# A change to a kernel

A Trainium2 kernel in Tile. Each change is traced through the code before it is run; then its result is given, and at the end why.

## The inputs

From the reference program:

~~~python
D_MODEL = 1024
BATCH = 1
SEQ = 512
DEPTH = 2
MIX_A = D_MODEL // 2
RET_HEADS = 4
RET_HEAD_DIM = (D_MODEL - MIX_A) // RET_HEADS
RET_WIDTH = RET_HEADS * RET_HEAD_DIM
IN_COLS = 2 * MIX_A + 4 * RET_WIDTH
CONV_WIDTH = 31
RET_CHUNK = 128
ROPE_BASE = 10000.0
S5_GROUP = 16
S5_GROUPS = D_MODEL // S5_GROUP
S5_STATE = 64
D_FF = 4 * D_MODEL
N_EVEN = (DEPTH + 1) // 2
N_ODD = DEPTH // 2
EPS = 1e-6
kernel_name = "hybrid_conv_retention_s5_adaln_encoder"
_drawn_inputs = setup_inputs
def setup_inputs(seed: int = 0) -> dict:
    key = jax.random.key(seed)
    ks = jax.random.split(key, 32)
    f32 = jnp.float32
    def nrm(k, shape, scale):
        return jax.random.normal(k, shape, f32) * scale
    P, G, Cg = S5_STATE, S5_GROUPS, S5_GROUP
    return {
        "x": nrm(ks[0], (BATCH, SEQ, D_MODEL), 1.0),
        "c": nrm(ks[1], (BATCH, D_MODEL), 1.0),
        "norm_g": 1.0 + nrm(ks[2], (DEPTH, 2, D_MODEL), 0.05),
        "ada_w": nrm(ks[3], (DEPTH, D_MODEL, 6 * D_MODEL), 0.5 * D_MODEL ** -0.5),
        "ada_b": nrm(ks[4], (DEPTH, 6 * D_MODEL), 0.02),
        "w_in": nrm(ks[5], (N_EVEN, D_MODEL, IN_COLS), D_MODEL ** -0.5),
        "conv_w": nrm(ks[6], (N_EVEN, CONV_WIDTH, MIX_A), CONV_WIDTH ** -0.5),
        "conv_b": nrm(ks[7], (N_EVEN, MIX_A), 0.02),
        "cln_g": 1.0 + nrm(ks[8], (N_EVEN, MIX_A), 0.05),
        "cln_b": nrm(ks[9], (N_EVEN, MIX_A), 0.02),
        "w_out": nrm(ks[10], (N_EVEN, MIX_A + RET_WIDTH, D_MODEL), (MIX_A + RET_WIDTH) ** -0.5),
        "s5_lam_re": -0.5 + nrm(ks[11], (N_ODD, 2, G, P), 0.01),
        "s5_lam_im": math.pi * jnp.arange(P, dtype=f32) + nrm(ks[12], (N_ODD, 2, G, P), 0.01),
        "s5_log_step": jax.random.uniform(ks[13], (N_ODD, 2, G), f32,
                                          math.log(1e-3), math.log(1e-1)),
        "s5_b_re": nrm(ks[14], (N_ODD, 2, G, P, Cg), (2 * Cg) ** -0.5),
        "s5_b_im": nrm(ks[15], (N_ODD, 2, G, P, Cg), (2 * Cg) ** -0.5),
        "s5_c_re": nrm(ks[16], (N_ODD, 2, G, Cg, P), 0.5),
        "s5_c_im": nrm(ks[17], (N_ODD, 2, G, Cg, P), 0.5),
        "s5_d": nrm(ks[18], (N_ODD, D_MODEL), 1.0),
        "w_glu_a": nrm(ks[19], (N_ODD, D_MODEL, D_MODEL), D_MODEL ** -0.5),
        "w_glu_b": nrm(ks[20], (N_ODD, D_MODEL, D_MODEL), D_MODEL ** -0.5),
        "w_fc1": nrm(ks[21], (DEPTH, D_MODEL, D_FF), D_MODEL ** -0.5),
        "w_fc2": nrm(ks[22], (DEPTH, D_FF, D_MODEL), D_FF ** -0.5),
        "norm_f": 1.0 + nrm(ks[23], (D_MODEL,), 0.05),
    }
def setup_inputs(seed=0):
    import zlib
    import numpy as np
    out = dict(_drawn_inputs(seed))
    spreads = {}
    factors = {'conv_b': 8.0,
     'cln_g': 7.474,
     'cln_b': 27.933,
     's5_lam_re': 200.0,
     's5_lam_im': 27.128,
     's5_log_step': 37.392,
     's5_b_re': 37.008,
     's5_b_im': 36.624,
     's5_c_re': 35.352,
     's5_c_im': 36.2}
    for name, (base, spread) in spreads.items():
        noise = np.random.default_rng([zlib.crc32(name.encode()), seed]).standard_normal(out[name].shape)
        drawn = base * np.exp(spread * noise) if base else spread * noise
        out[name] = jnp.asarray(drawn.astype(out[name].dtype))
    for name, factor in factors.items():
        out[name] = (out[name] * factor).astype(out[name].dtype)
    return out
~~~

## The kernel

This version passes the check below. Parts that the changes do not touch are left out, as marked.

~~~python
import math
import numpy as np
import concourse.bacc as bacc
import concourse.bass as bass
import concourse.tile as tile
from concourse import mybir
from contextlib import ExitStack
from concourse.bass_utils import run_bass_kernel_spmd as _run
F32 = mybir.dt.float32
F32R = mybir.dt.float32r
I32 = mybir.dt.int32
AF = mybir.ActivationFunctionType
ALU = mybir.AluOpType
MUL, ADD, SUB = ALU.mult, ALU.add, ALU.subtract
P = 128
S = 512
D = 1024
NT = D // P
FF = 4096
HEADS = 4
TAPS = 31
G = 64
L = 8
NK = S // L
EPS = 1e-6
def _units(w):
    k, m = w.shape
    v = w.reshape(k // 1024, 8, P, m // P, P)
    return np.ascontiguousarray(v.transpose(3, 0, 2, 1, 4)).reshape(m // P, k // 1024, P, 1024)
# ... lines 30 to 48 left out
def _layout(i):
# ... lines 50 to 78 left out
    o["bt"] = np.tile(bt.transpose(1, 0, 2, 3), (1, 8, 1, 1))
# ... lines 80 to 84 left out
def _fit(fn, lo, hi, deg):
    x = np.cos(np.pi * (np.arange(400) + 0.5) / 400) * (hi - lo) / 2 + (hi + lo) / 2
    return np.polynomial.Chebyshev.fit(x, fn(x), deg, domain=[lo, hi]).convert(
        kind=np.polynomial.Polynomial).coef
class Kern:
    def __init__(self, tc, a):
        self.tc, self.nc, self.a = tc, tc.nc, a
        self.bg = []
        self.debt = 0.0
        self.fill = []
        self.pin = False
        self.stack = ExitStack()
    def step(self, us):
        self.debt += us
        while self.debt > 0 and self.bg:
            try:
                c = next(self.bg[0])
                self.debt -= c
                self.spent = getattr(self, 'spent', 0) + c
            except StopIteration:
                self.bg.pop(0)
        if not self.bg:
            self.debt = 0.0
    def drain(self, until=None):
        while self.bg and (until is None or until in self.bg):
            self.step(1.0)
    def psum(self):
        return self.pp.tile([P, 512], F32, name="ps", tag="ps")
    def work(self, shape=(P, 512), dt=F32):
        return self.wk.tile(list(shape), dt, name="wk", tag="wk")
    def mm(self, out, lhsT, rhs, start=True, stop=True, **kw):
        i = self.nc.tensor.matmul(out, lhsT=lhsT, rhs=rhs, start=start, stop=stop, **kw)
        if self.pin:
            self.tc.keep_in_program_order(i)
        return i
    def load(self, out, src):
        self.tc.keep_in_program_order(self.nc.sync.dma_start(out, src))
    def load_unit(self, src):
        raw = self.raw.tile([P, 1024], F32, name="raw", tag="raw")
        self.load(raw, src)
        return raw
    def split_unit(self, raw):
        nc = self.nc
        hi = self.wh.tile([P, 1024], F32R, name="wh", tag="wh")
        lo = self.wl.tile([P, 1024], F32R, name="wl", tag="wl")
        nc.scalar.copy(hi, raw)
        nc.vector.tensor_tensor(lo, raw, hi.bitcast(F32), SUB)
        return hi, lo
    def unit(self, src):
        return self.split_unit(self.load_unit(src))
    def mm3(self, ps, w, k, x, first, last):
        hi, lo = w[0][:, k * P:(k + 1) * P], w[1][:, k * P:(k + 1) * P]
        self.mm(ps, hi, x[0], first, False)
        self.mm(ps, hi, x[1], False, False)
        self.mm(ps, lo, x[0], False, last)
    def gemm(self, srcs, xs, done, group=1, korder=range(8), pace=0.0):
# ... lines 141 to 143 left out
        while m < len(srcs):
            g = gs[min(gi, len(gs) - 1)]
            gi += 1
            part = srcs[m:m + g]
            ws = [self.unit(s) for s in part]
            pss = [self.psum() for _ in part]
            ks = list(korder)
            for n, k in enumerate(ks):
                for w, ps in zip(ws, pss):
                    self.mm3(ps, w, k, xs[k], n == 0, n == len(ks) - 1)
            for j, ps in enumerate(pss):
# ... lines 155 to 157 left out
    def split(self, src, dst=None, tag=("hh", "hl")):
        nc = self.nc
        hi = self.hp.tile([P, 512], F32R, name=tag[0], tag=tag[0])
        lo = self.hp.tile([P, 512], F32R, name=tag[1], tag=tag[1])
        nc.scalar.copy(hi, src)
        nc.vector.tensor_tensor(lo, src, hi.bitcast(F32), SUB)
        return hi, lo
    def col_sums(self, ps, col, tiles):
        for b in range(4):
            for n, t in enumerate(tiles):
                self.mm(ps[:, col + b:col + b + 1], t[:, b * P:(b + 1) * P], self.one,
                        n == 0, n == len(tiles) - 1)
    def rsqrt(self, ps, n, scale):
        nc = self.nc
        v = self.sm.tile([P, 16], F32, name="rv", tag="rv")[:, :n]
        r = self.sm.tile([P, 16], F32, name="rr", tag="rr")[:, :n]
        t = self.sm.tile([P, 16], F32, name="rt", tag="rt")[:, :n]
# ... lines 175 to 182 left out
    def bcast(self, ps, v):
        for b in range(4):
            self.mm(ps[:, b * P:(b + 1) * P], v[:, b:b + 1].broadcast_to([P, P]), self.ident)
    def add_sq(self, i, t):
        nc = self.nc
        if i == 0:
            self.ssq = self.acc.tile([P, 512], F32, name="ssq", tag="ssq")
            nc.scalar.activation(self.ssq, t, AF.Square)
        else:
            sq = self.work()
            nc.scalar.activation(sq, t, AF.Square)
            nc.vector.tensor_tensor(self.ssq, self.ssq, sq, ADD)
    def rstd(self):
        fill, self.fill = self.fill, []
        done = []
        if fill:
            done.append(self.ada_mm(fill[0]))
        ps = self.psum()
        self.col_sums(ps, 0, [self.ssq])
        r = self.rsqrt(ps, 4, 1.0 / D)
        if fill:
            done.append(self.ada_mm(fill[1]))
        pb = self.psum()
        self.bcast(pb, r)
        for d in done:
            self.ada_end(*d)
        return pb
    def norm_tile(self, i, pb, gs, sh, f32=False):
        nc = self.nc
        t = self.work()
        nc.vector.scalar_tensor_tensor(t, self.x[i], gs[:, i:i + 1], pb, MUL, MUL)
        if f32:
            h = self.work()
            nc.scalar.activation(h, t, AF.Identity, bias=sh[:, i:i + 1])
            return h
        hi = self.hp.tile([P, 512], F32R, name="hh", tag="hh")
        lo = self.hp.tile([P, 512], F32R, name="hl", tag="hl")
        nc.scalar.activation(hi, t, AF.Identity, bias=sh[:, i:i + 1])
        nc.vector.scalar_tensor_tensor(lo, t, sh[:, i:i + 1], hi.bitcast(F32), ADD, SUB)
        return hi, lo
    def ada_load(self, l, n):
        return [self.load_unit(self.a["adn"][l, n, h]) for h in range(2)]
    def ada_mm(self, blk):
        l, n, raws = blk
        ps = self.psum()
        for h in range(2):
            for g in range(4):
                self.mm(ps[32 * g:32 * g + 32, 0:256], self.cT[:, 4 * h + g:4 * h + g + 1].broadcast_to([P, 32]),
                        raws[h][:, g * 256:(g + 1) * 256], h == 0, h == 1, tile_position=(0, 32 * g))
        row = self.sm.tile([P, 256], F32, name="adr", tag="adr", bufs=3)
        self.nc.scalar.copy(row, ps[:, 0:256])
        return l, n, ps, row
    def ada_end(self, l, n, ps, row):
        nc = self.nc
        for j in range(2):
            self.mm(ps[:, j:j + 1], row[:, j * P:(j + 1) * P], self.sel)
        q = l * 48 + 2 * n
        i = nc.vector.tensor_tensor(self.mod[:, q:q + 2], ps[:, 0:2], self.adab[:, q:q + 2], ADD)
        if self.pin:
            self.tc.keep_in_program_order(i)
        w, c = n // 4, 2 * (n % 4)
        if w in (1, 4):
            c += (2 * l + (w == 4)) * NT
            nc.vector.scalar_tensor_tensor(self.gs[:, c:c + 2], self.mod[:, q:q + 2], 1.0,
                                           self.ng[:, c:c + 2], ADD, MUL)
    def ada(self, blk):
        self.ada_end(*self.ada_mm(blk))
    def ada_bg(self, l, ns):
        for n in ns:
            blk = (l, n, self.ada_load(l, n))
            yield 0.0
            self.ada(blk)
            yield 0.2
    def ada_fill(self, l, n):
        self.fill = [(l, n + i, self.ada_load(l, n + i)) for i in range(2)]
    def modc(self, l, w):
        return self.mod[:, l * 48 + w * 8:l * 48 + w * 8 + 8]
    def gsc(self, l, w):
        return self.gs[:, (2 * l + w) * NT:(2 * l + w + 1) * NT]
    def mixer0(self):
        nc, tc, a = self.nc, self.tc, self.a
        with tc.tile_pool(name="mx", bufs=1) as mx:
            cvw = mx.tile([P, 4 * TAPS], F32, name="cvw")
            cvp = mx.tile([P, 12], F32, name="cvp")
# ... lines 267 to 271 left out
            def ld(n):
                return [(0, n, self.ada_load(0, n)), (0, n + 4, self.ada_load(0, n + 4))]
            cur = ld(0)
            pb = self.rstd()
            hs = []
            for n in range(4):
                for blk in cur:
                    self.ada(blk)
                for i in (2 * n, 2 * n + 1):
                    hs.append(self.norm_tile(i, pb, self.gsc(0, 0), self.modc(0, 0)))
                if n == 0:
                    ws = [self.unit(s) for s in order[:4]]
                    pss = [self.psum() for _ in ws]
                if n < 3:
                    cur = ld(n + 1)
                for k in (2 * n, 2 * n + 1):
                    for w, ps in zip(ws, pss):
                        self.mm3(ps, w, k, hs[k], k == 0, k == 7)
            del cur
            self.load(cvw, a["cvw"])
            self.load(cvp, a["cvp"])
            mx2 = self.stack.enter_context(tc.tile_pool(name="mx2", bufs=1))
            rope = mx2.tile([P, 2, S], F32, name="rope")
            acc = [None] * 4
            sig = {}
            def conv(i, ap):
                ac = mx.tile([P, S], F32, name=f"cacc{i}", tag=f"cacc{i}")
                acc[i] = ac
                nc.scalar.activation(ac, ap[:, 0:S], AF.Identity, bias=cvp[:, i:i + 1],
                                     scale=cvw[:, i * TAPS:i * TAPS + 1])
                for t in range(1, TAPS):
                    nc.vector.scalar_tensor_tensor(ac, ap[:, t:t + S], cvw[:, i * TAPS + t:i * TAPS + t + 1],
                                                   ac, MUL, ADD)
                    yield 0.66
            def av_done(m, ps):
                i = m // 2
                if m % 2 == 0:
                    sg = self.work()
                    nc.scalar.activation(sg, ps, AF.Sigmoid)
                    sig[i] = sg
                    return
                ap = mx.tile([P, S + 30], F32, name="apad", tag="apad", bufs=2)
                nc.gpsimd.memset(ap[:, 0:15], 0.0)
                nc.gpsimd.memset(ap[:, S + 15:S + 30], 0.0)
                nc.vector.tensor_tensor(ap[:, 15:S + 15], ps, sig[i], MUL)
                self.bg.append(conv(i, ap))
            self.bg2 = self.ada_bg(0, list(range(8, 22)))
            def bg2():
                next(self.bg2, None)
            for m, ps in enumerate(pss):
                av_done(m, ps)
            self.gemm(order[4:], hs, lambda m, ps: (av_done(m + 4, ps), bg2()), pace=3.2)
            self.load(rope, a["k_rope"])
            qk = {}
            def rope_done(which):
                def f(m, ps):
                    t1 = self.work()
                    t2 = self.work()
                    sw = self.work()
                    nc.scalar.copy(sw[0:64], ps[64:128])
                    nc.scalar.copy(sw[64:128], ps[0:64])
                    nc.vector.tensor_tensor(t1, ps, rope[:, 0, :], MUL)
                    nc.vector.tensor_tensor(t2, sw, rope[:, 1, :], MUL)
                    r = mx2.tile([P, S], F32, name=f"{which}{m}", tag=f"{which}{m}")
                    nc.vector.tensor_tensor(r, t1, t2, ADD)
                    qk[which, m] = r
                    bg2()
                return f
            self.gemm([a["w_qk"][i, 0] for i in range(4)], hs, rope_done("q"), pace=2.6)
            self.gemm([a["w_qk"][4 + i, 0] for i in range(4)], hs, rope_done("k"), pace=2.6)
            vps = [self.psum() for _ in range(4)]
            for u in range(4):
                hi, lo = self.unit(a["w_v"][u])
                for kk in range(2):
                    k = 2 * u + kk
                    for t in range(4):
                        hh, hl = hs[k][0][:, t * P:(t + 1) * P], hs[k][1][:, t * P:(t + 1) * P]
                        wh, wl = hi[:, kk * 512:(kk + 1) * 512], lo[:, kk * 512:(kk + 1) * 512]
                        self.mm(vps[t], hh, wh, k == 0, False)
                        self.mm(vps[t], hh, wl, False, False)
                        self.mm(vps[t], hl, wh, False, k == 7)
                self.step(3.8)
                bg2()
            vt = []
            for t in range(4):
                v = mx2.tile([P, S], F32, name=f"v{t}", tag=f"v{t}")
                nc.scalar.copy(v, vps[t])
                vt.append(v)
            gt = {}
            def g_done(m, ps):
                sg = self.work()
                nc.scalar.activation(sg, ps, AF.Sigmoid)
                g = mx2.tile([P, S], F32, name=f"g{m}", tag=f"g{m}")
                nc.vector.tensor_tensor(g, ps, sg, MUL)
                gt[m] = g
            def load_dec(h):
                dec = mx2.tile([P, 896], F32, name="dec", tag="dec", bufs=3)
                self.load(dec, a["k_dec"][:, h, :])
                return dec
            decs = [load_dec(0), load_dec(1)]
# ... lines 372 to 374 left out
            def scores(h):
                pm[h] = []
                dec = decs.pop(0)
                if h < 2:
                    decs.append(load_dec(h + 2))
                for j in range(4):
                    ps = self.psum()
                    self.mm(ps, qk["k", h][:, j * P:(j + 1) * P], qk["q", h])
                    t = mx2.tile([P, S], F32, name="pm", tag="pm", bufs=6)
                    nc.vector.tensor_tensor(t, ps, dec[:, (3 - j) * P:(3 - j) * P + S], MUL)
                    pm[h].append(t)
            def values(h):
                rp = self.psum()
                for j in range(4):
                    self.mm(rp, vt[j][:, h * P:(h + 1) * P], pm[h][j], j == 0, j == 3)
                sq = self.work()
                nc.scalar.activation(sq, rp, AF.Square)
                nc.vector.tensor_tensor(gt[h], rp, gt[h], MUL)
                self.col_sums(stat, 4 * h, [sq])
            def gate_unit(m):
                self.gemm([a["w_g"][m, 0]], hs, lambda _, ps: g_done(m, ps), pace=2.0)
            as_ = []
            def ln_mean():
                pm_ = self.psum()
                for i in range(4):
                    self.mm(pm_, self.mean.broadcast_to([P, P]), acc[i], i == 0, i == 3)
                sqs = []
                for i in range(4):
                    nc.vector.tensor_tensor(acc[i], acc[i], pm_, SUB)
                    self.add_sq(i, acc[i])
            def ln_norm():
                ps = self.psum()
                self.col_sums(ps, 0, [self.ssq])
                r = self.rsqrt(ps, 4, 1.0 / 512)
                pb = self.psum()
                self.bcast(pb, r)
                for i in range(4):
                    nc.vector.scalar_tensor_tensor(acc[i], acc[i], cvp[:, 4 + i:5 + i], pb, MUL, MUL)
                    sg = self.work()
                    nc.scalar.activation(sg, acc[i], AF.Sigmoid, bias=cvp[:, 8 + i:9 + i])
                    nc.vector.scalar_tensor_tensor(acc[i], acc[i], cvp[:, 8 + i:9 + i], sg, ADD, MUL)
                    as_.append(self.split(acc[i]))
            scores(0)
            for h in range(HEADS):
# ... lines 419 to 431 left out
            for h in range(HEADS):
                pb = self.psum()
                self.bcast(pb, r[:, 4 * h:4 * h + 4])
                nc.vector.tensor_tensor(gt[h], gt[h], pb, MUL)
                rs.append(self.split(gt[h]))
            gate = self.modc(0, 2)
            def o_done(m, ps):
                xn = self.xp.tile([P, S], F32, name="x", tag="x")
                nc.vector.scalar_tensor_tensor(
                    xn.rearrange("p (j k) -> p k j", j=L), ps.rearrange("p (k j) -> p k j", j=L),
                    gate[:, m:m + 1], self.x[m].rearrange("p (k j) -> p k j", j=L), MUL, ADD)
                self.x[m] = xn
                self.add_sq(m, xn)
                bg2()
                if m == 4:
                    for _ in self.bg2:
                        pass
                    self.ada_fill(0, 22)
            self.gemm([a["w_out"][m, 0] for m in range(8)], as_ + rs, o_done, group=[4, 1])
            self.stack.pop_all().close()
    def mlp(self, l, pace=0.0, each=lambda n: None):
        nc, a = self.nc, self.a
        pb = self.rstd()
        hs = [self.norm_tile(i, pb, self.gsc(l, 1), self.modc(l, 3)) for i in range(8)]
        gate = self.modc(l, 5)
        for q in range(4):
            fs = []
            def f_done(m, ps):
                r = self.work()
                nc.scalar.activation(r, ps, AF.Relu)
                f = self.work()
                nc.scalar.activation(f, r, AF.Square)
                hi = self.fp.tile([P, 512], F32R, name="fh", tag="fh")
                lo = self.fp.tile([P, 512], F32R, name="fl", tag="fl")
                nc.scalar.copy(hi, f)
                nc.vector.tensor_tensor(lo, f, hi.bitcast(F32), SUB)
                fs.append((hi, lo))
                each(16 * q + m)
            self.gemm([a[f"fc1_{l}"][q * 8 + m, 0] for m in range(8)], hs, f_done,
                      group=[4, 1] if q == 0 else 1, pace=pace)
            def o_done(m, ps):
                nc.vector.scalar_tensor_tensor(self.x[m], ps, gate[:, m:m + 1], self.x[m], MUL, ADD)
                if q == 3:
                    self.add_sq(m, self.x[m])
                each(16 * q + 8 + m)
                if q == 3 and m == 5 and l == 0:
                    self.ada_fill(1, 10)
            self.gemm([a[f"fc2_{l}"][m, q] for m in range(8)], fs, o_done, pace=pace)
    def ops(self):
        V = self.nc.vector
        cost = [0.0]
        def charge(o):
            n = 1
            for d in o.shape[1:]:
                n *= d
            cost[0] += 0.07 + n / 960.0
        def take():
            c, cost[0] = cost[0], 0.0
            return c
        def tt(o, x, y, op=MUL):
            V.tensor_tensor(o, x, y, op)
            charge(o)
        def ts(o, x, s1, s2=None, op0=MUL, op1=None):
            V.tensor_scalar(o, x, s1, s2, op0, op1 if op1 is not None else (ADD if s2 is not None else ALU.bypass))
            charge(o)
        def stt(o, x, s, y, op0, op1):
            V.scalar_tensor_tensor(o, x, s, y, op0, op1)
            charge(o)
        def cp(o, x):
            V.tensor_copy(o, x)
            charge(o)
        def cmul(orr, oi, ar, ai, br, bi, t1, t2):
            tt(t1, ar, br)
            tt(t2, ai, bi)
            tt(orr, t1, t2, SUB)
            tt(t1, ar, bi)
            tt(t2, ai, br)
            tt(oi, t1, t2, ADD)
        return tt, ts, stt, cp, cmul, take
    def s5_powers(self, w1, w2, fr, fi, wo):
        nc, tc, a = self.nc, self.tc, self.a
        V = nc.vector
        tt, ts, stt, cp, cmul, take = self.ops()
        cnt = [0]
        def small():
            cnt[0] += 1
            return pa.tile([P, G], F32, name=f"s{cnt[0]}", tag=f"s{cnt[0]}")
        def wide():
            return pa.tile([P, 512], F32, name="wd", tag="wd", bufs=4)
        with tc.tile_pool(name="pa", bufs=1) as pa:
            t1, t2, t3, t4, t5 = (small() for _ in range(5))
            lr, li, dt, ph = small(), small(), small(), small()
            sgn = pa.tile([P, 1], F32, name="sgn")
            ki = pa.tile([P, G], I32, name="ki")
# ... lines 526 to 531 left out
            MAGIC = 12582912.0
# ... lines 533 to 565 left out
            def parts(v, bits):
                res = []
                for _ in range(3):
                    e = math.floor(math.log2(abs(v)))
                    q = 2.0 ** (e - bits + 1)
                    p = math.floor(v / q) * q
                    res.append(p)
                    v -= p
                return res + [v]
# ... lines 575 to 581 left out
            tt(t1, ph, ph)
            z = lambda y: np.sqrt(np.maximum(y, 0))
            hi2 = (math.pi * 1.0005) ** 2
            scoef = _fit(lambda y: np.sinc(z(y) / np.pi), 0.0, hi2, 8)
            ccoef = _fit(lambda y: np.cos(z(y)), 0.0, hi2, 9)
            for o, cf in ((si, scoef), (co, ccoef)):
                n = len(cf) - 1
# ... lines 589 to 596 left out
            pr = pa.tile([P, 9, G], F32, name="pr")
            pi = pa.tile([P, 9, G], F32, name="pi")
# ... lines 599 to 631 left out
            def unit(r, i):
                tt(t1, r, r)
                tt(t2, i, i)
                tt(t1, t1, t2, ADD)
                ts(t1, t1, -0.5, 1.5, MUL, ADD)
                tt(r, r, t1)
                tt(i, i, t1)
            def square(r, i):
                tt(t1, r, r)
                tt(t2, i, i)
                stt(i, i, 2.0, r, MUL, MUL)
                tt(r, t1, t2, SUB)
# ... lines 644 to 654 left out
            lo_r = pa.tile([P, G, 8], F32, name="lor")
            lo_i = pa.tile([P, G, 8], F32, name="loi")
            up_r = pa.tile([P, G, 8], F32, name="upr")
            up_i = pa.tile([P, G, 8], F32, name="upi")
# ... lines 659 to 682 left out
            for src in (fpr, fpi):
                t = wide().rearrange("p (g m) -> p g m", m=8)
                cp(t[0:64], src[0:64].rearrange("p m g -> p g m")[:, :, ::-1])
                cp(t[64:128], src[64:128].rearrange("p m g -> p g m"))
                win.append(t)
                yield take()
            for r in range(2):
# ... lines 690 to 699 left out
            B = 8
            for b in range(G // B):
                gsl = slice(b * B, (b + 1) * B)
                tb = [wide(), wide()]
                v4 = lambda t: t.rearrange("p (g u l) -> p g u l", g=B, u=8)
                ur = up_r[:, gsl].rearrange("p g (u o) -> p g u o", o=1).broadcast_to([P, B, 8, 8])
                ui = up_i[:, gsl].rearrange("p g (u o) -> p g u o", o=1).broadcast_to([P, B, 8, 8])
# ... lines 707 to 712 left out
    def s5_matrices(self, pl):
        nc, tc, a = self.nc, self.tc, self.a
        tt, ts, stt, cp, cmul, take = self.ops()
        def put(o, i):
            tc.keep_in_program_order(nc.gpsimd.dma_start(o, i))
        w1 = pl.tile([P, 512], F32, name="w1")
        w2 = pl.tile([P, 512], F32, name="w2")
        fri = pl.tile([P, 2, G], F32, name="fri")
        wori = pl.tile([P, 2, G, 8], F32, name="wori")
# ... lines 722 to 724 left out
        B = 8
        with tc.tile_pool(name="pb", bufs=1) as pb_:
            def tl(n, shape, bufs=2):
                return pb_.tile([P] + shape, F32, name=n, tag=n, bufs=bufs)
            def load(h):
                gh = slice(h * 4, h * 4 + 4)
                pb = tl("pb", [2, 512])
                bt = tl("bt", [2, 512])
                for r in range(2):
                    put(pb[:, r, :], self.d_pw[r:r + 1, :, gh, :].rearrange(
                        "o j g q -> j o (g q)").broadcast_to([8, 16, 512]))
                put(bt, a["bt"][h])
                return pb, bt
            def load_bc(b):
                bc = tl("bc", [4, B, 16])
                dk = pb_.tile([16, B, 16], F32, name="dk", tag="dk", bufs=2)
                put(bc.rearrange("p r g c -> p r (g c)"), a["bc"][b])
                put(dk.rearrange("p g c -> p (g c)"), a["dsk"][b])
                return bc, dk
            def windows(q):
                gq = slice(q * 16, (q + 1) * 16)
                kr = self.d_kr[4 * q:4 * q + 4].rearrange("b (g d c) q -> d c (b g) q", g=4, d=2)
                dt_ = self.d_t[:, gq].rearrange("(j c) g q -> j c g q", j=L)
                def join():
                    put(self.d_kk[:, gq, 0:112], kr[1, :, :, 0:112])
                    put(self.d_kk[:, gq, 112:240], kr[0])
                def row(j):
                    return lambda: put(dt_[j], self.d_kk[:, gq, (7 - j) * 16:(7 - j) * 16 + P])
                return [lambda: None, lambda: None, join, lambda: None] + [row(j) for j in range(L)]
            def next_late():
                if late:
                    late.pop(0)()
            late = []
            bc_next = load_bc(0)
            nxt = load(0)
            yield 2.0
            for b in range(G // B):
# ... lines 762 to 776 left out
                for s in range(2):
# ... lines 778 to 780 left out
                    e = tl("eb", [4, 2, P])
                    v4 = lambda t: t.rearrange("p (g i c) -> p g i c", g=4, i=8)
                    ve = lambda t: t.rearrange("p g (i c) -> p g i c", i=8)
                    crb = bc[:, 0, hg].rearrange("p g (o c) -> p g o c", o=1).broadcast_to([P, 4, 8, 16])
                    cib = bc[:, 1, hg].rearrange("p g (o c) -> p g o c", o=1).broadcast_to([P, 4, 8, 16])
                    wrb = wo[0][:, gh].rearrange("p g (i o) -> p g i o", o=1).broadcast_to([P, 4, 8, 16])
                    wib = wo[1][:, gh].rearrange("p g (i o) -> p g i o", o=1).broadcast_to([P, 4, 8, 16])
                    g2 = lambda t: t.rearrange("p (g q) -> p g q", g=4)
                    tt(v4(w1), crb, wrb)
                    tt(v4(w2), cib, wib)
# ... lines 791 to 794 left out
                    tt(v4(w2), cib, wrb)
                    stt(e[:, :, 1], g2(w1), -1.0, g2(w2), MUL, SUB)
                    yield take()
                    put(self.d_e[:, gh], e)
                    next_late()
                    ps = self.psum()
                    for n in range(4):
                        o = ps[32 * n:32 * n + 32, 0:P]
                        at = dict(tile_position=(0, 32 * n))
                        for r in range(2):
                            nc.tensor.matmul(o, lhsT=bp[r][:, s * 4 + n, :], rhs=e[:, n, r, :], start=r == 0,
                                             stop=False, **at)
                        o = ps[32 * n:32 * n + 16, 0:16]
                        for r in range(2):
                            nc.tensor.matmul(o, lhsT=bp[r][:, s * 4 + n, 16:32], rhs=e[:, n, r, 112:128], start=False,
                                             stop=False, **at)
                        nc.tensor.matmul(o, lhsT=self.ident[0:16, 0:16], rhs=dk[:, s * 4 + n, :], start=False,
                                         stop=True, **at)
                    kk = tl("kk", [P])
                    nc.scalar.copy(kk, ps[:, 0:P])
                    put(self.d_kr[b * 2 + s], kk)
                    pb, bt = nxt
                    h = b * 2 + s + 1
                    nxt = load(h) if h < 16 else None
                    next_late()
                    wi = tl("eb", [4, 2, P])
                    tt(w1, pb[:, 0], bt[:, 0])
                    tt(w2, pb[:, 1], bt[:, 1])
                    yield take()
                    tt(wi[:, :, 0], g2(w1), g2(w2), SUB)
                    tt(w1, pb[:, 0], bt[:, 1])
                    yield take()
                    tt(w2, pb[:, 1], bt[:, 0])
                    tt(wi[:, :, 1], g2(w1), g2(w2), ADD)
                    put(self.d_wi[:, gh], wi)
                    next_late()
                    yield take()
                if b % 2:
                    late += windows(b // 2)
            for f in late:
                f()
                yield 1.0
    def s5(self):
        nc, tc, a = self.nc, self.tc, self.a
        B = 8
        N = B * 66
        tiles = dict(bufs=1, reuse_waits="tile")
        def pin(i):
            return tc.keep_in_program_order(i)
        def tt(*args):
            pin(nc.vector.tensor_tensor(*args))
        with tc.tile_pool(name="s5", **tiles) as sp:
            mats = {}
            def load(b, *names):
                if b > 7:
                    return
                gsl = slice(b * B, (b + 1) * B)
                for n in names:
                    shape, src = {"wi": ([P, B, 2, P], self.d_wi[:, gsl]), "cs": ([P, 2, B * NK], self.d_tab[b]),
                                  "tt": ([P, B, P], self.d_t[:, gsl]), "e": ([P, B, 2, P], self.d_e[:, gsl])}[n]
                    t = sp.tile(shape, F32, name=n, tag=n, bufs=2)
                    self.load(t, src)
                    mats[n, b] = t
            load(0, "wi", "cs", "tt")
            load(1, "wi")
            load(0, "e")
            srcs = []
            for m in range(8):
                srcs += [a["w_gb"][m, 0], a["w_ga"][m, 0]]
            U = 4
            raws = [self.load_unit(s) for s in srcs[:U]]
            sr = sp.tile([P, 2, B, 66], F32, name="sr")
            nc.gpsimd.memset(sr, 0.0)
            dcys = []
            for n in range(2):
                d = sp.tile([P, B, 66], F32, name=f"dcy{n}")
                nc.gpsimd.memset(d, 0.0)
                dcys.append(d)
            def decays(b):
                d = dcys[b % 2]
                m = self.m8[:, b * B:(b + 1) * B].rearrange("p (g o) -> p g o", o=1)
                pin(nc.scalar.copy(d[0:64, :, 1:66], m[0:64].broadcast_to([64, B, 65])))
                pin(nc.scalar.copy(d[64:128, :, 0:65], m[64:128].broadcast_to([64, B, 65])))
            def turn(out, src):
                n = src.shape[0]
                i = nc.tensor.transpose(out, src, self.ident[0:n, 0:n])
                if self.pin:
                    pin(i)
            hs, us, mid_u = [], [], {}
            def turn_u(i):
                ps = self.psum()
                for j in range(4):
                    turn(ps[:, j * P:(j + 1) * P], hs[i][:, j * P:(j + 1) * P])
                t = sp.tile([64, B, 4, 2, 16], F32, name="tu", tag="tu")
                for q in range(2):
                    pin(nc.scalar.copy(t[:, :, :, q], ps[64 * q:64 * q + 64].rearrange("p (j g c) -> p g j c", g=B, j=4)))
                mid_u[i] = t.rearrange("p g j q c -> p g (j q c)")
            def turn_u2(i):
                t = mid_u.pop(i)
                ps = self.psum()
                for g in range(B):
                    turn(ps[:, g * NK:(g + 1) * NK], t[:, g])
                u = self.hp.tile([P, B, NK], F32, name="hl", tag="hl")
                pin(nc.scalar.copy(u, ps.rearrange("p (g k) -> p g k", g=B)))
                us.append(u)
            pb = self.rstd()
            for i in range(8):
                t = self.work()
                nc.vector.scalar_tensor_tensor(t, self.x[i], self.gsc(1, 0)[:, i:i + 1], pb, MUL, MUL)
                h = self.hp.tile([P, 512], F32, name="hh", tag="hh")
                nc.scalar.activation(h, t, AF.Identity, bias=self.modc(1, 0)[:, i:i + 1])
                hs.append(h)
                if i == 1:
                    ws = [self.split_unit(r) for r in raws]
                    adas = [(1, n, self.ada_load(1, n)) for n in (12, 13, 14)]
                if i == 4:
                    decays(0)
            load(1, "cs")
            for i in range(2):
                turn_u(i)
                turn_u2(i)
            p3 = lambda q: q.rearrange("p (g k) -> p g k", g=B)
            def inputs(b):
                wi = mats.pop(("wi", b))
                sps = [self.psum(), self.psum()]
                for r in range(2):
                    for g in range(B):
                        for h in (slice(0, 64), slice(64, P)):
                            self.mm(sps[r][h, g * NK:(g + 1) * NK], wi[:, g, r, h], us[b][:, g, :],
                                    tile_position=(0, h.start))
                return sps
            def scan(b, sps, mid):
                cs = mats.pop(("cs", b)).rearrange("p r (g k) -> p r g k", g=B)
                cc, ss = cs[:, 0], cs[:, 1]
                for r in range(2):
                    w1, w2 = self.work(), self.work()
                    tt(p3(w1), p3(sps[r]), cc, MUL)
                    tt(p3(w2), p3(sps[1 - r]), ss, MUL)
                    tt(sr[:, r, :, 1:65], p3(w1), p3(w2), ADD if r == 0 else SUB)
                xs = []
                dl = dcys[b % 2].rearrange("p g k -> p (g k)")
                for r in range(2):
                    xt = sp.tile([P, 2 + N], F32, name="xt", tag=f"xt{r}", bufs=1)
                    fl = sr[:, r].rearrange("p g k -> p (g k)")
                    pin(nc.vector.tensor_tensor_scan(xt[0:64, 2:N + 2], dl[0:64], fl[0:64], 0.0, MUL, ADD))
                    pin(nc.vector.tensor_tensor_scan(xt[64:128, 0:N][:, ::-1], dl[64:128][:, ::-1],
                                                     fl[64:128][:, ::-1], 0.0, MUL, ADD))
                    xs.append(xt[:, 2:N + 2].rearrange("p (g k) -> p g k", g=B)[:, :, 0:64])
                mid()
                hx = []
                for r in range(2):
                    w1, w2 = self.work(), self.work()
                    tt(p3(w1), xs[r], cc, MUL)
                    tt(p3(w2), xs[1 - r], ss, MUL)
                    o = sp.tile([P, B, NK], F32, name="hx", tag=f"hx{r}", bufs=1)
                    tt(o, p3(w1), p3(w2), SUB if r == 0 else ADD)
                    hx.append(o)
                return hx
            zs, yt = [], {}
            def outputs(b, hx):
                t, e = mats.pop(("tt", b)), mats.pop(("e", b))
                yp = self.psum()
                for n in range(4):
                    for x, w in ((us[b], t), (hx[0], e[:, :, 0]), (hx[1], e[:, :, 1])):
                        for half in range(2):
                            g = 4 * half + n
                            self.mm(yp[64 * half:64 * half + 64, n * P:(n + 1) * P], x[:, g, :], w[:, g, :],
                                    x is us[b], x is hx[1], tile_position=(0, 64 * half))
                zy = sp.tile([64, L, 2, 4, 16], F32, name="zy", tag="zy")
                for q in range(2):
                    pin(nc.scalar.activation(zy[:, :, q].rearrange("p i g c -> p g i c"),
                                             yp[64 * q:64 * q + 64].rearrange("p (g i c) -> p g i c", g=4, i=L),
                                             AF.Gelu_apprx_tanh))
                yt[b] = zy.rearrange("p i q g c -> p i (q g c)")
            def turn_z(b):
                zy = yt.pop(b)
                ps = self.psum()
                for i in range(L):
                    turn(ps[:, i * NK:(i + 1) * NK], zy[:, i])
                hi = self.hp.tile([P, 512], F32R, name="hh", tag="hh")
                pin(nc.scalar.copy(hi, ps))
                zs.append((hi, ps))
            def low(b):
                hi, ps = zs[b]
                lo = self.hp.tile([P, 512], F32R, name="hl", tag="hl")
                tt(lo, ps, hi.bitcast(F32), SUB)
                zs[b] = (hi, lo)
            gate = self.modc(1, 2)
            keep = {}
            def done(n, ps):
                m = n // 2
                if n % 2 == 0:
                    sg = self.work()
                    nc.scalar.activation(sg, ps, AF.Sigmoid)
                    keep[m] = sg
                    return
                t = self.work()
                nc.vector.tensor_tensor(t, ps, keep.pop(m), MUL)
                nc.vector.scalar_tensor_tensor(self.x[m], t, gate[:, m:m + 1], self.x[m], MUL, ADD)
                self.add_sq(m, self.x[m])
            pss = []
            def glu(b, ws, pss):
                for w, ps in zip(ws, pss):
                    self.mm3(ps, w, b, zs[b], b == 0, b == 7)
            sps = inputs(0)
            self.pin = True
            load(2, "wi")
            load(1, "tt", "e")
            for b in range(8):
                cur = sps
                if b + 2 < 8:
                    turn_u(b + 2)
                if b >= 1:
                    turn_z(b - 1)
                if b == 0:
                    adas = [self.ada_mm(blk) for blk in adas]
                if b == 1:
                    for m in adas:
                        self.ada_end(*m)
                    del adas
                hx = scan(b, cur, lambda: b >= 1 and low(b - 1))
                if b + 1 < 8:
                    decays(b + 1)
                    sps = inputs(b + 1)
                load(b + 3, "wi")
                load(b + 2, "cs")
                if b >= 1:
                    load(b + 1, "tt", "e")
                if b + 2 < 8:
                    turn_u2(b + 2)
                if b == 4:
                    raws = [self.load_unit(s) for s in srcs[U:U + 3]]
                if b >= 1:
                    if not pss:
                        pss = [self.psum() for _ in ws]
                    glu(b - 1, ws, pss)
                outputs(b, hx)
            self.pin = False
            turn_z(7)
            low(7)
        self.pin = False
        self.bg.append(self.ada_bg(1, list(range(15, 22))))
        with tc.tile_pool(name="wx", **tiles) as wx:
            w2, p2 = [], []
            for n, raw in enumerate(raws):
                hi = wx.tile([P, 1024], F32R, name=f"wxh{n}")
                lo = wx.tile([P, 1024], F32R, name=f"wxl{n}")
                nc.scalar.copy(hi, raw)
                nc.vector.tensor_tensor(lo, raw, hi.bitcast(F32), SUB)
                w2.append((hi, lo))
            p2 = [self.psum() for _ in w2]
            for b in range(7):
                glu(b, w2, p2)
            glu(7, ws, pss)
            glu(7, w2, p2)
            for n, ps in enumerate(pss + p2):
                done(n, ps)
            k = U + len(w2)
            self.gemm(srcs[k:14], zs, lambda n, ps: done(n + k, ps), pace=0.25)
            self.drain()
            self.ada_fill(1, 22)
            self.gemm(srcs[14:], zs, lambda n, ps: done(n + 14, ps))
    def run(self, out):
        nc, tc, a = self.nc, self.tc, self.a
        PS, DR = bass.MemoryType.PSUM, bass.MemoryType.DRAM
        with tc.tile_pool(name="cst", bufs=1) as cst, \
                tc.tile_pool(name="xp", bufs=10) as self.xp, \
                tc.tile_pool(name="hp", bufs=8) as self.hp, \
                tc.tile_pool(name="raw", bufs=7) as self.raw, \
                tc.tile_pool(name="wh", bufs=4) as self.wh, \
                tc.tile_pool(name="wl", bufs=4) as self.wl, \
                tc.tile_pool(name="wk", bufs=8) as self.wk, \
                tc.tile_pool(name="acc", bufs=1) as self.acc, \
                tc.tile_pool(name="sm", bufs=2) as self.sm, \
                tc.tile_pool(name="dr", bufs=1, space=DR) as dr, \
                tc.tile_pool(name="pp", bufs=8, space=PS) as self.pp:
            def ct(name, shape):
                return cst.tile(shape, F32, name=name)
            self.one = ct("one", [P, 1])
            self.sel = ct("sel", [P, 1])
            self.mean = ct("mean", [P, 1])
            nc.gpsimd.memset(self.mean, 1.0 / 512)
            nc.gpsimd.memset(self.one, 1.0)
            nc.gpsimd.memset(self.sel, 0.0)
            for g in range(4):
                nc.gpsimd.memset(self.sel[32 * g:32 * g + 1], 1.0)
            self.cT = ct("cT", [P, NT])
            cs = ct("cs", [P, NT])
            nc.sync.dma_start(self.cT, a["cT"])
            nc.scalar.activation(cs, self.cT, AF.Sigmoid)
            nc.vector.tensor_tensor(self.cT, self.cT, cs, MUL)
            self.x = []
            for i in range(8):
                x = self.xp.tile([P, S], F32, name="x", tag="x")
                nc.sync.dma_start(x, a["x"][i])
                self.x.append(x)
            self.ident = ct("ident", [P, P])
            self.ng = ct("ng", [P, 32])
            self.nf = ct("nf", [P, NT])
            self.adab = ct("adab", [P, 96])
            self.mod = ct("mod", [P, 96])
            self.gs = ct("gs", [P, 32])
            self.m8 = ct("m8", [P, G])
            nc.sync.dma_start(self.ident, a["k_id"])
            nc.sync.dma_start(self.ng, a["ng"])
            nc.sync.dma_start(self.adab, a["adab"])
            nc.sync.dma_start(self.nf, a["nf"])
            self.d_tab = dr.tile([8, P, 2, 512], F32, name="d_tab")
            self.d_pw = dr.tile([2, 8, G, P], F32, name="d_pw")
            self.d_e = dr.tile([P, G, 2, P], F32, name="d_e")
            self.d_wi = dr.tile([P, G, 2, P], F32, name="d_wi")
            self.d_kr = dr.tile([16, P, P], F32, name="d_kr")
            self.d_t = dr.tile([P, G, P], F32, name="d_t")
            self.d_kk = dr.tile([16, G, 240], F32, name="d_kk")
            self.mixer0()
            with tc.tile_pool(name="fp", bufs=8, side="right") as self.fp, tc.tile_pool(name="pl", bufs=1) as pl:
                self.bg.append(self.s5_matrices(pl))
                ada = self.ada_bg(1, list(range(10)))
                self.mlp(0, 3.4, lambda n: n % 6 >= 4 and next(ada, None))
                for _ in ada:
                    pass
                print("left", len(self.bg), self.debt)
                s0 = self.spent
                self.drain()
                print("spent", s0, self.spent)
            self.s5()
            with tc.tile_pool(name="fp", bufs=8, side="right") as self.fp:
                self.mlp(1)
            pb = self.rstd()
            for i in range(8):
                o = self.work()
                nc.vector.scalar_tensor_tensor(o, self.x[i], self.nf[:, i:i + 1], pb, MUL, MUL)
                (nc.sync if i % 2 else nc.scalar).dma_start(out[i], o)
def build(body, arrays, out_shape, out_name="out"):
    nc = bacc.Bacc("TRN2", target_bir_lowering=False, num_devices=1)
    args = {n: nc.dram_tensor(n, v.shape, mybir.dt.from_np(v.dtype), kind="ExternalInput").ap()
            for n, v in arrays.items()}
    out = nc.dram_tensor(out_name, out_shape, F32, kind="ExternalOutput").ap()
    with tile.TileContext(nc, schedule_with_timeline_sim=True) as tc:
        body(tc, args, out)
    r = _run(nc, [arrays], core_ids=[0])
    return r.results[0][out_name]
def kernel(**inputs):
    arrays = _layout(inputs)
    o = build(lambda tc, a, out: Kern(tc, a).run(out), arrays, (NT, P, S))
    o = o.reshape(D, L, NK).transpose(2, 1, 0).reshape(1, S, D)
    return np.ascontiguousarray(o)
~~~

## The check

Each version is built for the chip and then run in the instruction-level simulator with its race detector on. The run must end, and the outputs must be finite and agree with the reference within bounds. A version can fail by a data race, a semaphore race, a deadlock, NaN or inf, wrong values, a read of memory that it has not written, or a refusal by the build. The simulator fills memory that was never written with NaN and refuses most reads of bytes that still belong to an earlier tile. Tile gives a tile its slot at its first write; tiles of one tag take their slots in the order in which the code first writes them, while other ready work may be reordered; a deadlock over slots is found when the kernel is built.

## Change 1, to the kernel above

~~~diff
--- before.py
+++ after.py
@@ -897,22 +897,6 @@
                 u = self.hp.tile([P, B, NK], F32, name="hl", tag="hl")
                 pin(nc.scalar.copy(u, ps.rearrange("p (g k) -> p g k", g=B)))
                 us.append(u)
-            pb = self.rstd()
-            for i in range(8):
-                t = self.work()
-                nc.vector.scalar_tensor_tensor(t, self.x[i], self.gsc(1, 0)[:, i:i + 1], pb, MUL, MUL)
-                h = self.hp.tile([P, 512], F32, name="hh", tag="hh")
-                nc.scalar.activation(h, t, AF.Identity, bias=self.modc(1, 0)[:, i:i + 1])
-                hs.append(h)
-                if i == 1:
-                    ws = [self.split_unit(r) for r in raws]
-                    adas = [(1, n, self.ada_load(1, n)) for n in (12, 13, 14)]
-                if i == 4:
-                    decays(0)
-            load(1, "cs")
-            for i in range(2):
-                turn_u(i)
-                turn_u2(i)
             p3 = lambda q: q.rearrange("p (g k) -> p g k", g=B)
             def inputs(b):
                 wi = mats.pop(("wi", b))
@@ -996,7 +980,24 @@
             def glu(b, ws, pss):
                 for w, ps in zip(ws, pss):
                     self.mm3(ps, w, b, zs[b], b == 0, b == 7)
-            sps = inputs(0)
+            decays(0)
+            pb = self.rstd()
+            nc.scalar.activation(self.work()[:, 0:1], self.one, AF.Gelu_apprx_tanh)
+            for i in range(8):
+                t = self.work()
+                nc.vector.scalar_tensor_tensor(t, self.x[i], self.gsc(1, 0)[:, i:i + 1], pb, MUL, MUL)
+                h = self.hp.tile([P, 512], F32, name="hh", tag="hh")
+                nc.scalar.activation(h, t, AF.Identity, bias=self.modc(1, 0)[:, i:i + 1])
+                hs.append(h)
+                if i < 2:
+                    turn_u(i)
+                    turn_u2(i)
+                if i == 0:
+                    sps = inputs(0)
+                if i == 1:
+                    ws = [self.split_unit(r) for r in raws]
+                    adas = [(1, n, self.ada_load(1, n)) for n in (12, 13, 14)]
+            load(1, "cs")
             self.pin = True
             load(2, "wi")
             load(1, "tt", "e")
@@ -1008,14 +1009,14 @@
                     turn_z(b - 1)
                 if b == 0:
                     adas = [self.ada_mm(blk) for blk in adas]
+                hx = scan(b, cur, lambda: b >= 1 and low(b - 1))
+                if b + 1 < 8:
+                    decays(b + 1)
+                    sps = inputs(b + 1)
                 if b == 1:
                     for m in adas:
                         self.ada_end(*m)
                     del adas
-                hx = scan(b, cur, lambda: b >= 1 and low(b - 1))
-                if b + 1 < 8:
-                    decays(b + 1)
-                    sps = inputs(b + 1)
                 load(b + 3, "wi")
                 load(b + 2, "cs")
                 if b >= 1:
~~~

### Trace

1. The hunks, in order.
 - Hunk 1 removes the block `pb = self.rstd()` … `turn_u2(i)` from before `inputs` is defined. That block held the eight `hs` tiles ("hh"), `ws`, `adas`, `decays(0)`, `load(1, "cs")` and two u turns ("tu", "hl", PSUM "ps").
 - Hunk 2 puts the block after `glu`. `decays(0)` now comes before `rstd`, and a Gelu activation is added into a fresh "wk" tile. `turn_u`/`turn_u2` for 0 and 1 sit inside the norm loop, and `inputs(0)` (two "ps" tiles) runs at i == 0.
 - Hunk 3 moves the b == 1 `ada_end` calls behind `scan(1)`, `decays(2)` and `inputs(2)`. It touches three "ps" tiles, three "adr" rows and `self.mod`.

2. Names in the moved block. `inputs` needs `mats`, `us` and `self.psum`, and all exist at i == 0. `us[0]` is appended by `turn_u2(0)`, which is called just above `if i == 0`. `turn_u(0)` reads `hs[0]`, appended just above that. `mats["wi", 0]` comes from `load(0, "wi", "cs", "tt")`. `sps` is set at i == 0 and read by `cur = sps`; `ws` is set at i == 1 and first read at b == 1. `turn_u(2)` at b == 0 finds all eight `hs` filled. Every name is written before its first read.

3. Does `decays(0)` read filled bytes in its earlier place? It writes `dcys[0][0:64, :, 1:66]` and `[64:128, :, 0:65]` after `nc.gpsimd.memset(d, 0.0)`, which still precedes it. `self.m8` is filled in the powers part, in lines left out; the drain before `self.s5()` finishes that generator, so program order holds wherever the call sits inside `s5`. The copies are pinned on ScalarE and are called ahead of the other pinned copies. They wait on the memsets and on the writes of `self.m8`, which precede `s5`; the memsets wait at most on earlier pools that share the bytes, whose accessors all precede `s5`. Nothing in `rstd` feeds them, so there is no circle.

4. The new instruction: `nc.scalar.activation(self.work()[:, 0:1], self.one, AF.Gelu_apprx_tanh)`. The input is [P, 1] of SBUF, set to 1.0 by a memset in `run`, and the output is [P, 1] fp32 SBUF, legal for ScalarE. Nobody reads the result. Its tile takes one of eight "wk" slots at this write and needs no later reader to be released. The next "wk" writer is `t` for i = 0, first written after it. Could it block a slot cycle? The write depends on `self.one` and a free slot only; the earlier "wk" tiles belong to `mlp(0)`, which does not depend on `s5`. The neighbouring Identity activations and the other copies do not depend on which table was loaded, since the Trainium skill says copy and identity are in every set, and table loads are placed by the compiler.

5. Norm loop, first trips.
 - i = 0: `t` (wk), `h` (hh slot 1), `turn_u(0)` with one ps tile and four transposes into disjoint 128-column ranges. Then come two pinned copies to "tu" (bufs 1), `turn_u2(0)` with one ps tile and the copy to "hl", and `inputs(0)` with two ps tiles.
 - i = 1: the same without `inputs`. "tu" number 1 waits for the transposes that read "tu" number 0, and these depend on nothing later. Then the splits of four raws follow, and the ada loads.
 - i = 4: no decays now; only `t` and `h`.
 - i = 7: the last read of `pb`.
 PSUM held in the loop: `pb` 1, `sps` 2, and up to 1 or 2 turning tiles, plus leftovers of `rstd` that end by themselves. That is 5 or so of 8, and no tile waits on one that cannot finish.

6. "hh" and "hl" order. "hh" is first written by hs0..hs7, then by `hi` at b = 1, as before. "hl" goes u0, u1, then `turn_u2(2)` at b = 0. Interleaving changes neither sequence inside a tag. At b = 6, `low(5)` makes six lo tiles, with u6 and u7 live: 8 of 8. At b = 7, `low(6)` makes seven lo with u7: 8. The counts match the unchanged loop and fit.

7. The pinned SyncE loads. Sequence: wi0, cs0, tt0, wi1, e0, four raws, six ada raws, cs1, wi2, tt1, e1. The sequence is the same as before. "raw" has 7 slots: the four fill raws of blocks 10 and 11 are read by `ada_mm(fill[0])` and `ada_mm(fill[1])` in `rstd`, then four raws are split at i == 1, freeing room for the six. The splits read only raws and write wh/wl (4 each), never any tile that waits for cs1 or wi2. wi2 needs wi0 released by `inputs(0)`, which needs u0, wi0 and the two "ps" slots counted in step 5. The queue cannot close a circle.

8. Do the values of `inputs(0)` change? Each matmul uses start and stop True on its own 64 columns and 64 partitions, so nothing accumulates across a cleared bit. `self.pin` is False here, as at the old call. Its early tiles sit in their own banks, separate from `pb`, which VectorE is still reading, so no bank is shared between the engines.

9. The moved `ada_end`: can PSUM run out? At b = 0 the PE order is `turn_u(2)` 1, `ada_mm` 3, `inputs(1)` 2, `turn_u2(2)` 1, yp(0) 1. At b = 1 come `turn_u(3)` 1, `turn_z(0)` 1, `inputs(2)` 2, and only then the ada matmuls. Before `inputs(2)` can write, held for long are the 3 ada tiles and sps(1) 2, plus turn_z(0) 1 until `low(0)`: 6. The others (u2(2), yp(0), u(3)) are released by ScalarE copies and Gelu in pinned order, each depending only on PE work already issued. So 2 slots come free for `inputs(2)`, giving at worst 8. After that `ada_end` allocates no new ps and releases 3.

10. If slots were handed out strictly in rotation, would turn_z(0) meet an ada tile? Counting from `inputs(0)` as 0 and 1, with u(1) and u2(1) as 2 and 3, ada tiles are 5, 6, 7 and inputs(2) would be 14 and 15, which is 6 and 7 mod 8. Since slots come from a pool of free ones, this lines up with nothing. Checked against the code left in place: in its numbering (sps 0, 1; ada 3, 4, 5), turn_z(0) is 11, mod 8 equal to 3, and it stood before `ada_end` on the pinned PE queue. Rotation would have stopped that version, so the free-pool count in step 9 governs.

11. Pinned cross-engine circle at b = 1. VectorE: scan(1) first half, `low(0)`, second half, then the `ada_end` adds. PE: turn_u(3), turn_z(0), inputs(2), ada matmuls, turn_u2(3), glu(0), outputs(1). scan(1) needs sps(1), issued at b = 0, and `low(0)` needs turn_z(0), already ahead. inputs(2) needs u2(2) and wi2. The ada matmuls need rows copied by ScalarE from b = 0. outputs(1) needs the scan's hx. At glu(0), pss 4 + sps(2) 2 + u2(3) 1 = 7, then yp 1. The order is acyclic.

12. Readers of the delayed `mod`. n = 12, 13, 14 give q = 72, 74, 76, that is w = 3, first read by `modc(1, 3)` in `mlp(1)`. w = 3 is not in (1, 4), so `gs` is untouched. "adr" has 3 buffers and holds exactly three rows, with no other request before b = 1's `ada_end`.

13. Weighing. No step found a fault. The riskiest new access is the pair of "ps" tiles taken by `inputs(2)` while three ada tiles are held. It is closed by `tt(p3(w1), p3(sps[r]), cc, MUL)` together with the second product of scan(1), which release sps(1) without needing `ada_end`. What remains uncertain is the scheduler's treatment of the left-out pool space and tightness of PSUM. The forecast is a pass.

Verdict before the run: it passes the check (chance of passing: 88 in 100).

### Result

The version passed the check.

## Why change 1 passed

A near version deadlocked:

~~~text
DeadlockException: Deadlock detected!
Tile ps_6512 (needed by I-6522, InstMatmult from kernel.py::116) is waiting for a slot of tag 'ps' (without tag= or offset=, a tile's tag is its name) of pool 'pp' (bufs=8); all of that tag's slots are held by ps_6265, ps_6276, ps_6287, ps_6456, ps_6457, ps_6509, ps_6510, ps_6511.
Tile wi_6647 (needed by I-6648, InstDMACopy from kernel.py::121) is waiting for a slot of tag 'wi' (without tag= or offset=, a tile's tag is its name) of pool 's5' (bufs=2); all of that tag's slots are held by wi_6362, wi_6490.
If the tiles on a line above must be live at the same time, raise bufs= for their tag or give some of them another tag.
[cut]
~~~

From that version to this one:

~~~diff
--- before.py
+++ after.py
@@ -1014,4 +1014,8 @@
                     decays(b + 1)
                     sps = inputs(b + 1)
+                if b == 1:
+                    for m in adas:
+                        self.ada_end(*m)
+                    del adas
                 load(b + 3, "wi")
                 load(b + 2, "cs")
@@ -1026,8 +1030,4 @@
                         pss = [self.psum() for _ in ws]
                     glu(b - 1, ws, pss)
-                if b == 1:
-                    for m in adas:
-                        self.ada_end(*m)
-                    del adas
                 outputs(b, hx)
             self.pin = False
~~~

The tight place is b == 1, where `pss = [self.psum() for _ in ws]` takes four accumulators that stay live until `done`. The rule is in the code: "ps" has eight slots (`bufs=8`), and with `self.pin` set, `mm` keeps the matmuls in program order.

When `glu(0)` starts, `inputs(2)` holds two slots whose readers are in scan(2), one trip later. The three tiles of `ada_mm` stay held until `ada_end` has written and read their first two columns. With `ada_end` still ahead that makes 3 + 2 + 4 = 9. The change places `self.ada_end(*m)` after `inputs(b + 1)` and before `glu`, so three slots return first and 2 + 4 = 6 remain, plus short-lived tiles.

The near version had `ada_end` after `glu`. Its message shows ps_6512 waiting, with eight holders in runs of three, two and three. By order of creation these are likely the ada tiles, sps(2) and the first three of `pss`, with ps_6512 the fourth. Their release sat behind the waiting matmul on the pinned queue. The "wi" line likely follows from this: `load(5, "wi")` waits for wi3, which `inputs(3)` would release later.

On a chip. No chip run of this version is shown, and a pass in the simulator leaves that open.

The trace in hindsight. Step 11 decides it: its order puts the ada matmuls before `glu(0)` and counts "pss 4 + sps(2) 2 + u2(3) 1 = 7, then yp 1", which is at most 8. It does not say that three held ada tiles would have broken that count. Step 13 names the pair taken by `inputs(2)` as riskiest; the near run points to the four `pss` tiles instead. Step 3 rests on left-out lines for `self.m8`, and step 10 on an inference about how slots are handed out. The pass settles the doubt in step 13 about scheduling, PSUM and pool space for this build.

To carry over. When a change moves the last use of held PSUM tiles on a pinned queue, count the tag's live tiles at every later allocation that comes before the new place, long-lived accumulators above all, not just at the neighbouring call.
